# A change to a kernel

A Trainium2 kernel in Tile for eight cores. Each change is traced through the code before it is run; then its result is given, and at the end why.

## The inputs

From the reference program:

~~~python
D_MODEL = 1024
BATCH = 1
SEQ = 512
DEPTH = 2
N_MIXERS = 2
N_A_LAYERS = (DEPTH + 1) // 2
N_B_LAYERS = DEPTH // 2
D_FF = ((8 * D_MODEL // 3 + 127) // 128) * 128
RMS_EPS = 1e-6
A_HEADS = 4
A_DQK = D_MODEL // 8
A_DV = D_MODEL // 4
A_CHUNK = 128
A_CONV = 5
A_QK = 2 * A_HEADS * A_DQK
A_V = A_HEADS * A_DV
A_IN = A_QK + 2 * A_V + 4 * A_HEADS
B_GROUPS = ((128, 1), (512, 4), (2048, 16))
B_HEADS = 16
B_DH = D_MODEL // B_HEADS
B_WIDTH = B_HEADS * B_DH
B_IN = len(B_GROUPS) * 3 * B_WIDTH
kernel_name = "hybrid_mlstm_dilated_macaron"
_drawn_inputs = setup_float32
def setup_float32(seed: int = 0) -> dict:
    key = jax.random.key(0)
    ks = iter(jax.random.split(key, 24))
    f32 = jnp.float32
    def nrm(shape, scale):
        return jax.random.normal(next(ks), shape, f32) * scale
    def gain(shape):
        return 1.0 + nrm(shape, 0.05)
    x = nrm((BATCH, SEQ, D_MODEL), 1.0)
    norm_ffn1 = gain((DEPTH, D_MODEL))
    ffn1_gate = nrm((DEPTH, D_MODEL, D_FF), D_MODEL ** -0.5)
    ffn1_up = nrm((DEPTH, D_MODEL, D_FF), D_MODEL ** -0.5)
    ffn1_down = nrm((DEPTH, D_FF, D_MODEL), D_FF ** -0.5)
    norm_mix = gain((DEPTH, D_MODEL))
    a_w_in = nrm((N_A_LAYERS, D_MODEL, A_IN), D_MODEL ** -0.5)
    a_conv_w = nrm((N_A_LAYERS, A_CONV, A_QK), A_CONV ** -0.5)
    a_conv_b = nrm((N_A_LAYERS, A_QK), 0.02)
    ig_b = nrm((N_A_LAYERS, 2, A_HEADS), 0.1)
    fg_b = jnp.linspace(3.0, 6.0, A_HEADS, dtype=f32) + nrm((N_A_LAYERS, 2, A_HEADS), 0.1)
    a_gate_b = jnp.stack([ig_b[:, 0], fg_b[:, 0], ig_b[:, 1], fg_b[:, 1]], axis=1).reshape(N_A_LAYERS, 4 * A_HEADS)
    a_head_g = gain((N_A_LAYERS, A_V))
    a_w_out = nrm((N_A_LAYERS, A_V, D_MODEL), A_V ** -0.5)
    b_w_in = nrm((N_B_LAYERS, D_MODEL, B_IN), D_MODEL ** -0.5)
    b_w_out = nrm((N_B_LAYERS, B_WIDTH, D_MODEL), B_WIDTH ** -0.5)
    norm_ffn2 = gain((DEPTH, D_MODEL))
    ffn2_gate = nrm((DEPTH, D_MODEL, D_FF), D_MODEL ** -0.5)
    ffn2_up = nrm((DEPTH, D_MODEL, D_FF), D_MODEL ** -0.5)
    ffn2_down = nrm((DEPTH, D_FF, D_MODEL), D_FF ** -0.5)
    norm_final = gain((D_MODEL,))
    return {"x": x, "norm_ffn1": norm_ffn1, "ffn1_gate": ffn1_gate, "ffn1_up": ffn1_up,
            "ffn1_down": ffn1_down, "norm_mix": norm_mix, "a_w_in": a_w_in,
            "a_conv_w": a_conv_w, "a_conv_b": a_conv_b, "a_gate_b": a_gate_b,
            "a_head_g": a_head_g, "a_w_out": a_w_out, "b_w_in": b_w_in, "b_w_out": b_w_out,
            "norm_ffn2": norm_ffn2, "ffn2_gate": ffn2_gate, "ffn2_up": ffn2_up,
            "ffn2_down": ffn2_down, "norm_final": norm_final}
def setup_float32(seed=0):
    import zlib
    import numpy as np
    out = dict(_drawn_inputs(seed))
    spreads = {}
    factors = {'a_conv_b': 6.294}
    for name, (base, spread) in spreads.items():
        noise = np.random.default_rng([zlib.crc32(name.encode()), seed]).standard_normal(out[name].shape)
        drawn = base * np.exp(spread * noise) if base else spread * noise
        out[name] = __import__('jax').numpy.asarray(drawn.astype(out[name].dtype))
    for name, factor in factors.items():
        out[name] = (out[name] * factor).astype(out[name].dtype)
    return out
def setup_inputs():
    return {k: jnp.asarray(v).astype(jnp.bfloat16) for k, v in setup_float32(0).items()}
~~~

## The kernel

This version passes the check below. Parts that the changes do not touch are left out, as marked.

~~~python
import numpy as np
import ml_dtypes
from concourse import mybir
import concourse.bass as bass
from concourse.masks import make_identity
AF = mybir.ActivationFunctionType
ALU = mybir.AluOpType
BF = mybir.dt.bfloat16
F32 = mybir.dt.float32
I32 = mybir.dt.int32
CORES = ("core_a", "core_b", "hbm")
GROUPS = [list(range(8))]
D, FF, SEQ = 1024, 352, 512
EPS = 1e-6
MT = [(0, 128), (128, 128), (256, 96)]
# ... lines 16 to 26 left out
def _tables():
    rel = np.zeros((128, 4, 576), np.float32)
    c, k = np.arange(64), np.arange(128)
    for hf in range(2):
        for pair in range(2):
            q = rel[:, 2 * hf + pair]
            n = hf * 64 + c
            for x in range(2):
# ... lines 35 to 42 left out
                own = np.concatenate([hf * 256 + 4 * c + j for j in cls])
# ... lines 44 to 60 left out
def kernel(tc, ins, outs):
# ... lines 62 to 68 left out
    with ExitStack() as st:
# ... lines 70 to 75 left out
        def bank(name, dt=F32):
            return pp.tile([128, 512 if dt == F32 else 1024], dt, name=name, tag="bank")
# ... lines 78 to 82 left out
        ident = cst.tile([128, 128], BF, name="ident")
# ... lines 84 to 88 left out
        onesf = cst.tile([128, 128], F32, name="onesf")
        nc.vector.memset(onesf[:], 1.0)
        phase = ExitStack()
        ph = phase.enter_context(tc.sbuf_pool(name="ph0", bufs=2))
# ... lines 93 to 103 left out
        for nm in ("norm_ffn1", "norm_mix", "norm_ffn2", "norm_final"):
            l = 1 if nm == "norm_final" else 2
            src = ins[nm][:].rearrange("(c p) -> c p", p=128) if l == 1 else ins[nm][:, :].rearrange("l (c p) -> (l c) p", p=128)
# ... lines 107 to 110 left out
        mark = {}
# ... lines 112 to 116 left out
        def load_ffn(nm, l, after=None, between=None):
            ds = []
            g = wp.tile([128, 8, FF], BF, name="wg", bufs=2)
            u = wp.tile([128, 8, FF], BF, name="wu", bufs=2)
            d = wp.tile([128, 3, D], BF, name="wd", bufs=2)
            ds.append(nc.sync.dma_start(out=g[:], in_=ins[nm + "_gate"][l].rearrange("(c p) f -> p c f", p=128)))
            ds.append(nc.sync.dma_start(out=u[:], in_=ins[nm + "_up"][l].rearrange("(c p) f -> p c f", p=128)))
            if between is not None:
                between()
            ds.append(nc.sync.dma_start(out=d[:, 0:2, :], in_=ins[nm + "_down"][l, 0:256, :].rearrange("(c p) f -> p c f", p=128)))
            ds.append(nc.sync.dma_start(out=d[:96, 2, :], in_=ins[nm + "_down"][l, 256:352, :]))
            if after is not None:
                for d_ in ds:
                    gate(d_, after)
            return g, u, d
# ... lines 132 to 134 left out
        half = pid % 2
        xo_in = cst.tile([64, D], BF, name="xo_in")
        for hf in range(2):
            nc.sync.dma_start(out=xo_in[hf * 32:(hf + 1) * 32, :], in_=x[0, bass.ds(pid * 32 + hf * 256, 32), :])
        a2a = [[xp.tile([128, 8, 256], BF, name=f"a2a{i}_{hf}") for hf in range(2)] for i in range(2)]
        ag = [xp.tile([128, 2, 8, 8, 32], BF, name=f"ag{i}") for i in range(2)]
        rsg = [xp.tile([128, 2, 8, 32], F32, name=f"rsg{i}") for i in range(2)]
        shared = [t[:] for p in a2a for t in p] + [t[:] for t in ag] + [t[:] for t in rsg]
        cc = st.enter_context(tc.collective(replica_groups=GROUPS, shared_outs=shared, sems=34))
        ag = [ag[0], ag[1], ag[0], ag[1], ag[0]]
        rsg = [rsg[0], rsg[1], rsg[0], rsg[1], rsg[0]]
        fin = ag[1][:].rearrange("p h r c t -> p (h r c t)").rearrange("p (r f) -> p r f", r=8)
        sems = iter(cc.sems)
        def bcast(o, i, **kw):
            s = next(sems)
            inc = cc.remote_dma_broadcast_einops(o, i, remote_sem=s, **kw)
            cc.wait_inc(s, inc, acquire=[o])
# ... lines 152 to 155 left out
        def gain(nm, i=0):
            o = goff[nm, i]
            return gT[:, o:o + 8]
# ... lines 159 to 174 left out
        def rsqrt_col(dst, vh, t):
            nc.vector.tensor_scalar(dst.bitcast(I32), vh.bitcast(I32), -0.5, float(0x5EF759DF), ALU.mult, ALU.add)
            for _ in range(2):
                nc.vector.scalar_tensor_tensor(t, dst, vh, dst, ALU.mult, ALU.mult)
                nc.vector.scalar_tensor_tensor(dst, t, 1.5, dst, ALU.subtract, ALU.mult)
        h0 = [ph.tile([128, 8, 256], BF, name="h0", bufs=2) for _ in range(2)]
        g1 = gain("norm_ffn1", 0)
        def norm0(hf):
            ss = wk.tile([128, 2], F32, name="ss0")
            for i in range(2):
                sq = ph.tile([128, D], BF, name="sq0")
# ... lines 186 to 194 left out
            for i in range(2):
# ... lines 196 to 198 left out
                pt = bank("pt", BF)
# ... lines 200 to 222 left out
        hg = cst.tile([128, 256], BF, name="hg")
# ... lines 224 to 227 left out
        wvo = wp.tile([128, 8, 512], BF, name="wvo")
# ... lines 229 to 232 left out
        wao = wp.tile([128, 2, D], BF, name="wao")
# ... lines 234 to 239 left out
        def load_b(pieces):
            for n in pieces:
                g, i = n // 3, n % 3
                dst = wbv[:, :, g, :] if i == 2 else wbq[:, :, 2 * g + i, :]
# ... lines 244 to 272 left out
        def glu(dst, g, u, rs, shape, first=None):
            src = g
            if rs is not None:
# ... lines 276 to 278 left out
                if first is not None:
                    after(m_, first)
                src = gs[:]
            sg = wk.tile(shape, F32, name="sg")
            nc.scalar.activation(sg[:], src, AF.Silu)
            return nc.vector.tensor_tensor(dst, sg[:], u, ALU.mult)
        def ffn(rhs, w, hf, rs=None, mid=None):
            wg, wu, wd = w
            ps = bank2("psg")
            for m in range(2):
                for gi, ww in enumerate((wg, wu)):
                    o = ps[:, m * 512 + gi * 256:m * 512 + gi * 256 + 256]
                    for c in range(8):
                        mark["ffn"] = nc.tensor.matmul(o, lhsT=ww[:, c, m * 128:(m + 1) * 128], rhs=rhs(hf, c), start=c == 0, stop=c == 7)
            pv = ps[:].rearrange("p (m g t) -> p g m t", m=2, g=2)
            a01 = wk.tile([128, 2, 256], BF, name="a01", bufs=2)
            ga = glu(a01[:], pv[:, 0], pv[:, 1], rs, [128, 2, 256])
            if mid is not None:
                mid()
            ps = bank("psg2")
            for gi, ww in enumerate((wg, wu)):
                for c in range(8):
                    nc.tensor.matmul(ps[:96, gi * 256:gi * 256 + 256], lhsT=ww[:, c, 256:352], rhs=rhs(hf, c), start=c == 0, stop=c == 7)
            a2 = wk.tile([96, 256], BF, name="a2", bufs=2)
            glu(a2[:], ps[:96, 0:256], ps[:96, 256:512], None if rs is None else rs[0:96], [96, 256], ga)
            acts = [a01[:, 0, :], a01[:, 1, :], a2[:]]
            stage = wk.tile([128, 8, 8, 32], BF, name="stage", bufs=2)
            for pair in range(2):
                pss_ = [bank("psd") for _ in range(2)]
                for ms_ in ((0, 1), (2,)):
                    for k in range(2):
                        for cc_ in range(2):
                            c = 4 * pair + 2 * k + cc_
                            for m in ms_:
                                mm = MT[m][1]
                                nc.tensor.matmul(pss_[k][:, cc_ * 256:(cc_ + 1) * 256], lhsT=wd[:mm, m, c * 128:(c + 1) * 128], rhs=acts[m], start=m == 0 and cc_ == 0, stop=m == 2 and cc_ == 1)
                for k in range(2):
                    put(stage, 2 * pair + k, pss_[k], k)
            return stage
        def proj_out(wo, yT, nk=1):
            stage = wk.tile([128, 8, 8, 32], BF, name="stage", bufs=2)
            for c2 in range(4):
                ps = bank("psd")
                for cc_ in range(2):
                    c = 2 * c2 + cc_
                    for k in range(nk):
                        nc.tensor.matmul(ps[:, cc_ * 256:(cc_ + 1) * 256], lhsT=wo[:, k, c * 128:(c + 1) * 128], rhs=yT[:, k, :], start=k == 0, stop=k == nk - 1)
                put(stage, c2, ps, c2 % 2)
            return stage
        rown = [None, None]
        def rms_own(hf):
            sq = wk.tile([128, 256], BF, name="sq")
            nc.scalar.activation(sq[:], xo[hf][:], AF.Square)
            pss = bank("pss")
            for c in range(8):
                nc.tensor.matmul(pss[:, 0:32], lhsT=ones[:], rhs=sq[:, c * 32:(c + 1) * 32], start=c == 0, stop=c == 7)
            ms = wk.tile([128, 32], F32, name="ms")
            nc.vector.tensor_scalar(ms[:], pss[:, 0:32], 0.5 / D, 0.5 * EPS, ALU.mult, ALU.add)
            rs = wk.tile([128, 32], F32, name="rs", bufs=4)
            rt = wk.tile([128, 32], F32, name="rt")
            rsqrt_half(rs[:], ms[:], rt[:])
            rown[hf] = rs
            return rs
        def scaled(hf, g, dt):
            xg = wk.tile([128, 256], dt, name="xg")
            nc.vector.tensor_tensor(xg[:].rearrange("p (c t) -> p c t", c=8), xo[hf][:].rearrange("p (c t) -> p c t", c=8), g.unsqueeze(2).to_broadcast([128, 8, 32]), ALU.mult)
            return xg
        def norm_own(hf, g):
            xg = scaled(hf, g, F32)
            rs = rms_own(hf)
            h = wk.tile([128, 256], BF, name="hown")
            nc.vector.tensor_tensor(h[:].rearrange("p (c t) -> p c t", c=8), xg[:].rearrange("p (c t) -> p c t", c=8), rs[:].unsqueeze(1).to_broadcast([128, 8, 32]), ALU.mult)
            return h
        nx = [0, 0]
        def a2a_send(hf, stage):
            buf = a2a[nx[hf] % 2][hf]
            nx[hf] += 1
            bcast(buf[:], stage[:].rearrange("p s c t -> p s (c t)"), rearrange="R p S f -> S p R f")
            return buf
        def reduce_x(hf, buf, scale, senders=range(8), rs=None):
            ps = bank("psr")
            for r in senders:
                nc.tensor.matmul(ps[:, 0:256], lhsT=ident[:], rhs=buf[:, r, :], start=r == senders[0], stop=r == senders[-1])
            src = ps[:, 0:256]
            if rs is not None:
                t = wk.tile([128, 256], F32, name="xr", bufs=1)
                nc.vector.tensor_tensor(t[:].rearrange("p (c t) -> p c t", c=8), src.rearrange("p (c t) -> p c t", c=8), rs[:].unsqueeze(1).to_broadcast([128, 8, 32]), ALU.mult)
                src = t[:]
            nc.vector.scalar_tensor_tensor(xo[hf][:], src, scale, xo[hf][:], ALU.mult, ALU.add)
        def finish_x(hf, g, i):
            xg = scaled(hf, g, BF)
            bcast(ag[i][:, hf].rearrange("p r c t -> p r (c t)"), xg[:], repeat="R p f -> S p R f")
            rs = rms_own(hf)
            bcast(rsg[i][:, hf], rs[:], repeat="R p f -> S p R f")
        def exchange(hf, stage, scale, g, i, rs=None):
            with tc.high_priority():
                reduce_x(hf, a2a_send(hf, stage), scale, rs=rs)
                finish_x(hf, g, i)
        class Pending:
            def __init__(self, hf, buf, scale, rs, g, i):
                self.hf, self.buf, self.scale, self.rs, self.g, self.i = hf, buf, scale, rs, g, i
            def reduce(self):
                hf = self.hf
                self.ps = ps = bank("psr")
                for r in range(8):
                    nc.tensor.matmul(ps[:, 0:256], lhsT=ident[:], rhs=self.buf[:, r, :], start=r == 0, stop=r == 7)
                src = ps[:, 0:256]
                if self.rs is not None:
                    t = wk.tile([128, 256], F32, name="xr", bufs=1)
                    nc.vector.tensor_tensor(t[:].rearrange("p (c t) -> p c t", c=8), src.rearrange("p (c t) -> p c t", c=8), self.rs[:].unsqueeze(1).to_broadcast([128, 8, 32]), ALU.mult)
                    src = t[:]
                nc.vector.scalar_tensor_tensor(xo[hf][:], src, self.scale, xo[hf][:], ALU.mult, ALU.add)
                xg = scaled(hf, self.g, BF)
                if self.i is None:
                    self.xg = xg
                    self.sq = wk.tile([128, 256], BF, name="sq")
                    nc.scalar.activation(self.sq[:], xo[hf][:], AF.Square)
                    return
                bcast(ag[self.i][:, hf].rearrange("p r c t -> p r (c t)"), xg[:], repeat="R p f -> S p R f")
                self.sq = wk.tile([128, 256], BF, name="sq")
                nc.scalar.activation(self.sq[:], xo[hf][:], AF.Square)
            def norm(self):
                if self.i is None:
                    return self.final()
                pss = self.ps[:, 256:288]
                for c in range(8):
                    nc.tensor.matmul(pss, lhsT=ones[:], rhs=self.sq[:, c * 32:(c + 1) * 32], start=c == 0, stop=c == 7)
# ... lines 406 to 408 left out
                nc.vector.tensor_scalar(ms[:], pss, 0.5 / D, 0.5 * EPS, ALU.mult, ALU.add)
                rsqrt_half(rs[:], ms[:], rt[:])
                rown[self.hf] = rs
                bcast(rsg[self.i][:, self.hf], rs[:], repeat="R p f -> S p R f")
            def final(self):
# ... lines 414 to 416 left out
                for q in range(2):
                    for c in range(8):
                        nc.tensor.matmul(pss[32 * q:32 * q + 32], lhsT=self.sq[:, c * 32:(c + 1) * 32], rhs=ones[:, 0:1], start=c == 0, stop=c == 7)
                ms = wk.tile([128, 3], F32, name="msf")
                r = slice(p0, p0 + 64)
                nc.vector.tensor_scalar(ms[r, 0:1], pss, 0.5 / D, 0.5 * EPS, ALU.mult, ALU.add)
                rsqrt_col(ms[r, 1:2], ms[r, 0:1], ms[r, 2:3])
                pt = bank("pft", BF)
                for c in range(8):
                    pr = p0 + 32 * (c // 4)
                    nc.tensor.transpose(pt[pr:pr + 32, (c % 4) * 128:(c % 4 + 1) * 128], self.xg[:, c * 32:(c + 1) * 32], ident[:])
                ot = wk.tile([128, 512], BF, name="ot")
                nc.vector.tensor_scalar(ot[r], pt[r, 0:512], ms[r, 1:2], None, ALU.mult)
                bcast(fin[r], ot[r], repeat="R p f -> S p R f")
            def store(self):
                p0 = 64 * self.hf
                orow = out[0].rearrange("(h r t) d -> h t r d", h=2, r=8)[self.hf]
                for q in range(2):
                    for k in range(2):
                        (nc.sync, nc.scalar)[k].dma_start(out=orow[:, 4 * k:4 * k + 4, q * 512:(q + 1) * 512], in_=fin[p0 + 32 * q:p0 + 32 * q + 32, 4 * k:4 * k + 4])
        def ffn_placed(i, w, hf, pend):
            wg, wu, wd = w
            H = ag[i]
            rs = norm_of(i, hf)
            def gate_up(m, rb):
                m0, mm = MT[m]
# ... lines 443 to 449 stand in the diff
                nc.scalar.activation(sg[:mm], gs[:mm], AF.Silu)
                a = wk.tile([128, 256], BF, name=f"act{m}")
                def last():
                    nc.vector.tensor_tensor(a[:mm], sg[:mm], ps[:mm, 256:512], ALU.mult)
                return a, last
            acts = [None] * 3
            acts[2], f = gate_up(2, rs)
            f()
            acts[0], f = gate_up(0, rs)
            if pend is not None:
                pend.reduce()
# ... lines 461 to 463 left out
            if pend is not None:
                pend.norm()
            stage = wk.tile([128, 8, 8, 32], BF, name="stage", bufs=2)
            pd = [bank2("psd2") for _ in range(2)]
            for ms_ in ((2, 0), (1,)):
                for pair in range(2):
                    for k in range(2):
                        for cc_ in range(2):
                            c = 4 * pair + 2 * k + cc_
                            for m in ms_:
                                mm = MT[m][1]
                                nc.tensor.matmul(pd[pair][:, (2 * k + cc_) * 256:(2 * k + cc_ + 1) * 256], lhsT=wd[:mm, m, c * 128:(c + 1) * 128], rhs=acts[m][:mm], start=m == 2 and cc_ == 0, stop=m == 1 and cc_ == 1)
            for pair in range(2):
                for k in range(2):
                    o = stage[:, :, 4 * pair + 2 * k:4 * pair + 2 * k + 2, :].rearrange("p s c t -> p c s t")
# ... lines 479 to 481 left out
                    else:
                        nc.scalar.copy(o, i_)
            return stage
        def norm_of(i, hf):
            return rsg[i][:, hf].rearrange("p r t -> p (r t)")
        def rhs_of(t):
            return lambda hf, c: t[:, hf, :, c, :]
        def natural(t):
            hn = ph.tile([128, 8, 512], BF, name="hn", bufs=1)
            for hf in range(2):
                nc.vector.tensor_copy(hn[:, :, hf * 256:(hf + 1) * 256].rearrange("p c (r t) -> p r c t", r=8), t[:, hf])
            return hn
        def rhs0(hf, c):
            return h0[hf][:, c, :]
        exchange(0, ffn(rhs0, w1, 0, None, lambda: (norm0(1), residual(), setup_conv())), 0.5, gain("norm_mix", 0), 0)
        buf1 = a2a_send(1, ffn(rhs0, w1, 1))
        phase.close()
        ph = phase.enter_context(tc.sbuf_pool(name="phA", bufs=2, reuse_waits="tile"))
        H = ag[0]
        own, oth = half * 256, 256 - half * 256
        def rows(t, d_, first):
            if d_ == 0:
                return t[0:1, bass.ds(own if first else oth, 256)]
            return t[32:33, bass.ds(oth if first else own, 256)][:, ::-1]
# ... lines 506 to 514 left out
            nc.gpsimd.memset(t[:, 0:2], 0.0)
            nc.gpsimd.memset(t[:, 514:516], 0.0)
        v1 = ph.tile([128, 4, 257], BF, name="v1", bufs=1)
        nc.gpsimd.memset(v1[:, :, 256:257], 1.0)
        go = ph.tile([128, 4, 256], F32, name="go", bufs=1)
        rcol = ph.tile([128, 8], F32, name="rcol", bufs=1)
        Mr = ph.tile([33, 512], BF, name="Mr", bufs=1)
        Mo = ph.tile([33, 256], BF, name="Mo", bufs=1)
        qT = ph.tile([128, 256], BF, name="qT", bufs=1)
        kT = ph.tile([128, 512], BF, name="kT", bufs=1)
        acol = ph.tile([128, 2, 4], F32, name="acol", bufs=1)
        fl = ph.tile([128, 2, 2], F32, name="fl", bufs=1)
        E = [ph.tile([128, 4, 256], F32, name=f"E{d_}", bufs=1) for d_ in range(2)]
        P = [ph.tile([128, 4, 256], BF, name=f"P{d_}", bufs=1) for d_ in range(2)]
        Bc, ac, an, fo = tf, ir, ab, mn
        stage = wk.tile([128, 8, 8, 32], BF, name="stage", bufs=2)
        gat = bank("gat")
        pqk = [bank2("pqk") for _ in range(2)]
        tw = slice(0, 2)
        def gates_mm(hf):
            for c in range(8):
                nc.tensor.matmul(gat[:97, hf * 256:(hf + 1) * 256], lhsT=wgt[:, c, :], rhs=H[:, hf, :, c, :], start=c == 0, stop=c == 7)
        def gates_ev(hf):
            hs = slice(hf * 256, (hf + 1) * 256)
            rv = slice(256 - hf * 256, 512 - hf * 256)
            nc.vector.tensor_tensor(gs[:, hs], gat[:97, hs], norm_of(0, hf)[0:97], ALU.mult)
            nc.scalar.activation(tf[:, hs], gs[0:33, hs], AF.Tanh, scale=0.5, bias=gbh[:])
            sides = ((0, hs, slice(None)), (32, rv, slice(None, None, -1)))
            for p, dst, o in sides:
                nc.gpsimd.tensor_scalar(ir[p:p + 1, dst][:, o], gs[64 + p:65 + p, hs], gbc[64 + p:65 + p, :], None, ALU.add)
            for p, dst, o in sides:
                nc.vector.tensor_scalar(mn[p:p + 1, dst][:, o], gs[p:p + 1, hs], gbc[p:p + 1, :], 0.0, ALU.add, ALU.min)
            for p, dst, o in sides:
                nc.vector.scalar_tensor_tensor(ab[p:p + 1, dst][:, o], tf[p:p + 1, hs], -1.0, tf[p:p + 1, hs], ALU.mult, ALU.max)
        def qk_mm(i, hf):
            for c in range(8):
                mm = nc.tensor.matmul(pqk[i][:, hf * 256:(hf + 1) * 256], lhsT=wqk[:, c, i, :], rhs=H[:, hf, :, c, :], start=c == 0, stop=c == 7)
            return mm
        def qk_ev(i, hf):
            nc.vector.tensor_tensor(pad[i][:, 2 + hf * 256:258 + hf * 256], pqk[i][:, hf * 256:(hf + 1) * 256], norm_of(0, hf), ALU.mult)
        def nat(hf):
            hn = ph.tile([128, 8, 256], BF, name="hn")
            nc.vector.tensor_copy(hn[:].rearrange("p c (r t) -> p r c t", r=8), H[:, hf])
            return hn
        def rcol_of(hf):
            pr = bank("prc")
            for b in range(2):
                nc.tensor.matmul(pr[:, b:b + 1], lhsT=norm_of(0, hf)[0:1, b * 128:(b + 1) * 128], rhs=onesf[0:1, 0:1], start=True, stop=True)
            r_ = rcol[:, 4 * hf:4 * hf + 4]
            nc.vector.tensor_copy(r_[:, 0:2], pr[:, 0:2])
            nc.vector.tensor_scalar(r_[:, 2:4], r_[:, 0:2], 0.5, None, ALU.mult)
        def vo_mm(hf, hn, b):
            ps = bank("psv")
# ... lines 568 to 573 stand in the diff
            nc.vector.tensor_scalar(v1[:, bass.ds(slot + b, 1), 0:256], ps[:, 0:256].unsqueeze(1), r_[:, b:b + 1], None, ALU.mult)
            g_ = go[:, 2 * hf + b, :]
            nc.scalar.activation(g_, ps[:, 256:512], AF.Tanh, scale=r_[:, 2 + b:3 + b])
            nc.gpsimd.tensor_scalar(g_, g_, 0.5, 0.5, ALU.mult, ALU.add)
            nc.gpsimd.tensor_tensor(g_, g_, hg[:], ALU.mult)
        def conv_mm(i):
            pc = bank2("pcv")
            for j in range(5):
                nc.tensor.matmul(pc[:, 0:512], lhsT=dg[:, 5 * i + j, :], rhs=pad[i][:, j:j + 512], start=j == 0, stop=False)
            nc.tensor.matmul(pc[:, 0:512], lhsT=cb[:, i, :], rhs=onesr[0:1, :], start=False, stop=True)
            return pc
        def conv_act(dst, pc, o):
            th = ph.tile([128, 256], F32, name="th", bufs=3)
            src = pc[:, bass.ds(o, 256)]
            nc.scalar.activation(th[:], src, AF.Tanh, scale=0.5)
            return lambda: nc.vector.scalar_tensor_tensor(dst, th[:], 1.0, src, ALU.add, ALU.mult)
        ET = mybir.EngineType
        with tc.manual_schedule(engines={ET.PE, ET.Activation, ET.DVE}):
# ... lines 592 to 595 left out
            reduce_x(1, buf1, 0.5)
            xg1 = scaled(1, gain("norm_mix", 0), BF)
            bcast(ag[0][:, 1].rearrange("p r c t -> p r (c t)"), xg1[:], repeat="R p f -> S p R f")
            hn0 = nat(0)
            qk_mm(1, 0)
            rs1 = rms_own(1)
            bcast(rsg[0][:, 1], rs1[:], repeat="R p f -> S p R f")
            qk_ev(1, 0)
            rcol_of(0)
            ps0 = vo_mm(0, hn0, 0)
            vo_ev(0, ps0, 0)
            gates_mm(1)
            qk_mm(0, 1)
            mark["A"] = qk_mm(1, 1)
            gates_ev(1)
            nc.scalar.activation(ab[:], ab[:], AF.Ln, scale=0.5, bias=halfc[:])
            qk_ev(0, 1)
# ... lines 613 to 640 stand in the diff
                r = slice(32 * d_, 32 * d_ + 1)
                nc.tensor.matmul(psM[d_][:, 0:256], lhsT=onesr[r, 0:128], rhs=Mo[r, :], start=True, stop=True)
                for b in range(4):
                    nc.tensor.matmul(pcol[d_][:, b:b + 1], lhsT=an[r, b * 128:(b + 1) * 128], rhs=onesf[r, 0:1], start=True, stop=True)
# ... lines 645 to 653 stand in the diff
                nc.vector.tensor_tensor(X[:, 0:256], m, tri[:, d_, :], ALU.add)
# ... lines 655 to 731 stand in the diff
        for n, g in ((1, gain("norm_ffn1", 1)), (2, gain("norm_mix", 1))):
            for hf in range(2):
                rs_own = rown[hf]
                with tc.manual_schedule(engines=PLACED):
# ... lines 736 to 742 stand in the diff
        rel = ph.tile([128, 4, 576], BF, name="rel", bufs=1)
        gate(nc.sync.dma_start(out=rel[:].rearrange("p a b -> p (a b)"), in_=rel_d[:, :]), mark["rel"])
        H = ag[3]
        rcb = [ph.tile([128, 4], F32, name=f"rcb{hf}", bufs=1) for hf in range(2)]
        qt = [[ph.tile([128, 4, 64], BF, name=f"qt{g}_{hf}", bufs=1) for hf in range(2)] for g in range(3)]
        kt = [ph.tile([128, 512], BF, name=f"kt{g}", bufs=1) for g in range(3)]
        kedge = ph.tile([128, 2, 64], BF, name="kedge", bufs=1)
        v0 = ph.tile([128, 4, 128], BF, name="v0", bufs=1)
        vedge = ph.tile([64, 2, 128], BF, name="vedge", bufs=1)
        HC = [ph.tile([128, 8, 256], BF, name=f"hc{hf}", bufs=1) for hf in range(2)]
        HE = [ph.tile([128, 8, 64], BF, name=f"he{hf}", bufs=1) for hf in range(2)]
        rrow = [ph.tile([1, 256], F32, name=f"rrow{hf}", bufs=1) for hf in range(2)]
        v12 = ph.tile([128, 4, 256], BF, name="v12", bufs=1)
        def qk_pair(hf, items):
            ps = bank("psq")
            for n, (g, i) in enumerate(items):
                for c in range(8):
                    mm_ = nc.tensor.matmul(ps[:, n * 256:(n + 1) * 256], lhsT=wbq[:, c, 2 * g + i, :], rhs=H[:, hf, :, c, :], start=c == 0, stop=c == 7)
            mark.setdefault("B", mm_)
            rs = norm_of(3, hf)
            rj = rs.rearrange("p (n j) -> p j n", j=4)
            for n, (g, i) in enumerate(items):
                src = ps[:, n * 256:(n + 1) * 256]
                sj = src.rearrange("p (n j) -> p j n", j=4)
                if i == 0:
                    nc.vector.scalar_tensor_tensor(qt[g][hf][:], sj, slp[:, 2:3], rj, ALU.mult, ALU.mult)
                elif g == 0:
# ... lines 770 to 772 left out
                    e_ = slice(192, 256) if hf == 0 else slice(0, 64)
                    nc.vector.tensor_tensor(kedge[:, hf, :], src[:, e_], rs[:, e_], ALU.mult)
# ... lines 775 to 778 left out
        def by_class(hf):
            for j in range(4):
                k = j if hf == 0 else j ^ 1
                (nc.vector if j < 2 else nc.gpsimd).tensor_copy(
                    HC[hf][:, :, k * 64:(k + 1) * 64].rearrange("p c (r m) -> p r c m", r=8),
                    H[:, hf].rearrange("p r c (m j) -> p r c m j", j=4)[:, :, :, :, j],
                )
            nc.gpsimd.tensor_copy(HE[hf][:].rearrange("p c (r t) -> p r c t", r=2), H[:, hf, 6:8] if hf == 0 else H[:, hf, 0:2])
        def cols(hf):
            ps = bank("prc")
# ... lines 789 to 791 left out
            nc.scalar.copy(d_, row.rearrange("p (n a x) -> p a x n", a=2, x=2))
            for b in range(2):
                nc.tensor.matmul(ps[:, b:b + 1], lhsT=rrow[hf][:, b * 128:(b + 1) * 128], rhs=onesf[0:1, 0:1], start=True, stop=True)
            nc.tensor.matmul(ps[0:64, 2:3], lhsT=row[:, 192:256] if hf == 0 else row[:, 0:64], rhs=onesf[0:1, 0:1], start=True, stop=True)
            nc.vector.tensor_copy(rcb[hf][:, 0:2], ps[:, 0:2])
            nc.vector.tensor_copy(rcb[hf][0:64, 2:3], ps[0:64, 2:3])
        def v_block(hf, pair):
            ps = bank("psv")
            for c in range(8):
                nc.tensor.matmul(ps[:, 0:384], lhsT=HC[hf][:, c, pair * 128:(pair + 1) * 128], rhs=wbv[:, c, :, :], start=c == 0, stop=c == 7)
            nc.scalar.activation(v0[:, 2 * hf + pair, :], ps[:, 0:128], AF.Copy, scale=rcb[hf][:, pair:pair + 1])
            for x in range(2):
                r = slice(64 * x, 64 * x + 64)
                nc.scalar.activation(v12[r, 2 * pair + (hf ^ x), :], ps[r, 128:384], AF.Copy, scale=rcb[hf][r, pair:pair + 1])
        def v_edge(hf):
            ps = bank("psv")
            for c in range(8):
                nc.tensor.matmul(ps[0:64, 0:128], lhsT=HE[hf][:, c, :], rhs=wbv[:, c, 0, :], start=c == 0, stop=c == 7)
            nc.scalar.activation(vedge[:, hf, :], ps[0:64, 0:128], AF.Copy, scale=rcb[hf][0:64, 2:3])
        live = {}
        def scores(step):
            hf, pair, hh = step // 4, step // 2 % 2, step % 2
            hs = slice(64 * hh, 64 * hh + 64)
# ... lines 815 to 825 left out
            nc.vector.tensor_tensor_reduce(sc[:], pa[:, o:o + 576], rel[:, 2 * hf + pair, :], slp[:, hh:hh + 1], 3.0e38, ALU.add, ALU.min, mx[:, 0:1])
            e = ph.tile([128, 576], BF, name="e", bufs=3)
            nc.scalar.activation(e[:], sc[:], AF.Exp, bias=mx[:, 0:1], scale=-1.0, accum_out=mx[:, 1:2])
            live[step] = [mx, e, None]
        def turn(step):
            hf = step // 4
            mx, e, _ = live[step]
            pt = bank("pet", BF)
            for i, o in enumerate((0, 128, 256, 320, 448)):
                nc.tensor.transpose(pt[:, i * 128:(i + 1) * 128], e[:, o:o + 128], ident[:])
# ... lines 836 to 841 left out
        yTs = [None, None]
# ... lines 843 to 859 left out
        def finish(hf, pair):
            if pair == 0:
                yTs[hf] = ph.tile([128, 256], BF, name="yTb")
            pt = bank("pyt", BF)
# ... lines 864 to 870 left out
        with tc.manual_schedule(engines=PLACED):
# ... lines 872 to 923 left out
        with tc.manual_schedule(engines=PLACED):
# ... lines 925 to 935 left out
~~~

## The check

Each version is built for the chip and then run in the instruction-level simulator with its race detector on. The run must end, and the outputs must be finite and agree with the reference within bounds. A version can fail by a data race, a semaphore race, a deadlock, NaN or inf, wrong values, a read of memory that it has not written, or a refusal by the build. The simulator fills memory that was never written with NaN and refuses most reads of bytes that still belong to an earlier tile. Tile gives a tile its slot at its first write; tiles of one tag take their slots in the order in which the code first writes them, while other ready work may be reordered; a deadlock over slots is found when the kernel is built.

## Change 1, to the kernel above

~~~diff
--- before.py
+++ after.py
@@ -443,7 +443,8 @@
                 ps = bank("psg1")
                 for gi, ww in enumerate((wg, wu)):
                     for c in range(8):
-                        mark["ffn"] = nc.tensor.matmul(ps[:mm, gi * 256:gi * 256 + 256], lhsT=ww[:, c, m0:m0 + mm], rhs=H[:, hf, :, c, :], start=c == 0, stop=c == 7)
+                        mark["ffn"] = mm_ = nc.tensor.matmul(ps[:mm, gi * 256:gi * 256 + 256], lhsT=ww[:, c, m0:m0 + mm], rhs=H[:, hf, :, c, :], start=c == 0, stop=c == 7)
+                mark.setdefault("F", mm_)
                 gs = wk.tile([128, 256], F32, name="gs")
                 nc.vector.tensor_tensor(gs[:mm], ps[:mm, 0:256], rs[0:mm], ALU.mult)
                 sg = wk.tile([128, 256], F32, name="sg")
@@ -568,6 +569,20 @@
             for c in range(8):
                 nc.tensor.matmul(ps[:], lhsT=hn[:, c, b * 128:(b + 1) * 128], rhs=wvo[:, c, :], start=c == 0, stop=c == 7)
             return ps
+        def v_mm(hf, hn, o):
+            ps = bank("psv")
+            for b in range(2):
+                for c in range(8):
+                    nc.tensor.matmul(ps[:, b * 256:(b + 1) * 256], lhsT=hn[:, c, b * 128:(b + 1) * 128], rhs=wvo[:, c, o:o + 256], start=c == 0, stop=c == 7)
+            return ps
+        def v_ev(hf, src, b):
+            slot = half * 2 if hf == 0 else 2 - half * 2
+            nc.vector.tensor_scalar(v1[:, bass.ds(slot + b, 1), 0:256], src.unsqueeze(1), rcol[:, 4 * hf + b:4 * hf + b + 1], None, ALU.mult)
+        def o_ev(hf, src, b):
+            g_ = go[:, 2 * hf + b, :]
+            nc.scalar.activation(g_, src, AF.Tanh, scale=rcol[:, 4 * hf + 2 + b:4 * hf + 3 + b])
+            nc.gpsimd.tensor_scalar(g_, g_, 0.5, 0.5, ALU.mult, ALU.add)
+            nc.gpsimd.tensor_tensor(g_, g_, hg[:], ALU.mult)
         def vo_ev(hf, ps, b):
             slot = half * 2 if hf == 0 else 2 - half * 2
             r_ = rcol[:, 4 * hf:4 * hf + 4]
@@ -613,28 +628,26 @@
             qk_ev(1, 1)
             hn1 = nat(1)
             ps1 = vo_mm(0, hn0, 1)
+            rcol_of(1)
             pcq = conv_mm(0)
             pck = conv_mm(1)
-            pv1 = [vo_mm(1, hn1, 0)]
+            pv = v_mm(1, hn1, 0)
             nc.vector.tensor_tensor_scan(Bc[:], mn[:], ab[:], 0.0, ALU.add, ALU.add)
             nc.vector.tensor_tensor(ac[:], ir[:], Bc[:], ALU.subtract)
-            vo_ev(0, ps1, 1)
+            nc.vector.tensor_tensor_scan(Mr[:], ac[:], ac[:], 0.0, ALU.max, ALU.max)
             fq = conv_act(qT[:], pcq, own)
-            nc.vector.tensor_tensor_scan(Mr[:], ac[:], ac[:], 0.0, ALU.max, ALU.max)
             for d_ in range(2):
                 p = 32 * d_
                 nc.scalar.copy(an[p:p + 1, 0:256], rows(ac, d_, True))
                 nc.scalar.activation(an[p:p + 1, 256:512], rows(ac, d_, False), AF.Identity, bias=slp[p:p + 1, 3:4])
+            fk0 = conv_act(kT[:, 0:256], pck, own)
+            fk1 = conv_act(kT[:, 256:512], pck, oth)
             for d_ in range(2):
                 nc.vector.tensor_copy(Mo[32 * d_:32 * d_ + 1, :], rows(Mr, d_, True))
-            fk0 = conv_act(kT[:, 0:256], pck, own)
-            fk1 = conv_act(kT[:, 256:512], pck, oth)
+                nc.gpsimd.tensor_tensor(fo[32 * d_:32 * d_ + 1, 0:256], rows(Mr, d_, True), rows(Bc, d_, True), ALU.add)
             fq()
             fk0()
             fk1()
-            for d_ in range(2):
-                nc.gpsimd.tensor_tensor(fo[32 * d_:32 * d_ + 1, 0:256], rows(Mr, d_, True), rows(Bc, d_, True), ALU.add)
-            rcol_of(1)
             psM = [bank("psM") for _ in range(2)]
             pcol = [psM[d_][:, 256:264] for d_ in range(2)]
             for d_ in range(2):
@@ -645,9 +658,14 @@
             pS = bank2("pS")
             for sb in range(4):
                 nc.tensor.matmul(pS[:, sb * 256:(sb + 1) * 256], lhsT=kT[:, sb * 128:(sb + 1) * 128], rhs=qT[:], start=True, stop=True)
-            pv1.append(vo_mm(1, hn1, 1))
+            for d_ in range(2):
+                r = slice(32 * d_, 32 * d_ + 1)
+                for b in range(2):
+                    nc.tensor.matmul(pck[:, 512 + 2 * d_ + b:513 + 2 * d_ + b], lhsT=fo[r, b * 128:(b + 1) * 128], rhs=onesf[r, 0:1], start=True, stop=True)
+            pog = v_mm(1, hn1, 256)
             for d_ in range(2):
                 nc.vector.tensor_copy(acol[:, d_, :], pcol[d_][:, 0:4])
+            Xs = []
             for d_ in range(2):
                 m = psM[d_][:, 0:256]
                 X = ph.tile([128, 384], F32, name="X")
@@ -655,77 +673,95 @@
                 tb = slice(128, 256) if d_ == 0 else slice(0, 128)
                 dm = tri[:, 0, 0:128] if d_ == 0 else tri[:, 1, 128:256]
                 nc.vector.tensor_tensor(X[:, 256:384], m[:, tb], dm, ALU.add)
+                Xs.append((d_, tb, m, X))
+            parts = []
+            for d_, tb, m, X in Xs:
                 for sb, dst, src in ((d_, slice(0, 256), X[:, 0:256]), (2, slice(0, 256), m), (3, slice(0, 256), m), (1 - d_, tb, X[:, 256:384])):
                     nc.scalar.activation(E[d_][:, sb, dst], src, AF.Exp, bias=acol[:, d_, sb:sb + 1], scale=-1.0)
-                    nc.vector.scalar_tensor_tensor(P[d_][:, sb, dst], pS[:, sb * 256:(sb + 1) * 256][:, dst], 0.25 * 128.0 ** -0.5, E[d_][:, sb, dst], ALU.mult, ALU.mult)
-                vo_ev(1, pv1[d_], d_)
+                    parts.append((d_, sb, dst))
+                if d_ == 0:
+                    nc.scalar.activation(fl[:].rearrange("p d b -> p (d b)"), pck[:, 512:516], AF.Exp, scale=-1.0)
+            v_ev(0, ps1[:, 0:256], 1)
+            for b in range(2):
+                v_ev(1, pv[:, b * 256:(b + 1) * 256], b)
+            for d_, sb, dst in parts:
+                nc.vector.scalar_tensor_tensor(P[d_][:, sb, dst], pS[:, sb * 256:(sb + 1) * 256][:, dst], 0.25 * 128.0 ** -0.5, E[d_][:, sb, dst], ALU.mult, ALU.mult)
+            o_ev(0, ps1[:, 256:512], 1)
+            for b in range(2):
+                o_ev(1, pog[:, b * 256:(b + 1) * 256], b)
+            pns = []
             for d_ in range(2):
-                r = slice(32 * d_, 32 * d_ + 1)
-                for b in range(2):
-                    nc.tensor.matmul(pcol[d_][:, 4 + b:5 + b], lhsT=fo[r, b * 128:(b + 1) * 128], rhs=onesf[r, 0:1], start=True, stop=True)
-            for d_ in range(2):
-                nc.scalar.activation(fl[:, d_, :], pcol[d_][:, 4:6], AF.Exp, scale=-1.0)
-            pns = []
-            for tb in range(2):
                 pn = bank2("psN")
-                for d_ in range(2):
+                for tb in range(2):
                     sbs = [0, 1, 2, 3]
                     if tb == d_:
                         sbs.remove(1 - d_)
                     for i, sb in enumerate(sbs):
-                        nc.tensor.matmul(pn[:, d_ * 512:d_ * 512 + 257], lhsT=P[d_][:, sb, tb * 128:(tb + 1) * 128], rhs=v1[:, sb, :], start=i == 0, stop=i == len(sbs) - 1)
-                pns.append(pn[:].rearrange("p (d f) -> p d f", d=2))
-            ys, s2s, rrs, y1s = [], [], [], []
-            for tb in range(2):
-                den = pns[tb][:, :, 256]
+                        nc.tensor.matmul(pn[:, tb * 512:tb * 512 + 257], lhsT=P[d_][:, sb, tb * 128:(tb + 1) * 128], rhs=v1[:, sb, :], start=i == 0, stop=i == len(sbs) - 1)
+                pns.append(pn[:].rearrange("p (t f) -> p t f", t=2))
+            y1s, ys, ybs = [], [], []
+            for d_ in range(2):
+                den = pns[d_][:, :, 256]
                 rr = ph.tile([128, 2], F32, name="rr", bufs=2)
-                nc.vector.scalar_tensor_tensor(rr[:], den, -1.0, fl[:, :, tb], ALU.mult, ALU.max)
+                nc.vector.scalar_tensor_tensor(rr[:], den, -1.0, fl[:, d_, :], ALU.mult, ALU.max)
                 nc.vector.tensor_tensor(rr[:], den, rr[:], ALU.max)
                 nc.vector.reciprocal(rr[:], rr[:])
-                y1 = ph.tile([128, 256], F32, name="y1")
-                nc.scalar.activation(y1[:], pns[tb][:, 0, 0:256], AF.Copy, scale=rr[:, 0:1])
-                rrs.append(rr)
-                y1s.append(y1)
-            s2 = ph.tile([128, 3, 2], F32, name="s2", bufs=1)
+                for tb in range(2):
+                    n_ = pns[d_][:, tb, 0:256]
+                    if d_ == 0:
+                        y1 = ph.tile([128, 256], F32, name="y1")
+                        nc.scalar.activation(y1[:], n_, AF.Copy, scale=rr[:, tb:tb + 1])
+                        y1s.append(y1)
+                    else:
+                        y = ph.tile([128, 256], F32, name="y")
+                        nc.vector.scalar_tensor_tensor(y[:], n_, rr[:, tb:tb + 1], y1s[tb][:], ALU.mult, ALU.add)
+                        ys.append(y)
+            s2 = [ph.tile([128, 3], F32, name=f"s2{tb}", bufs=1) for tb in range(2)]
             for tb in range(2):
-                y = ph.tile([128, 256], F32, name="y")
-                nc.vector.scalar_tensor_tensor(y[:], pns[tb][:, 1, 0:256], rrs[tb][:, 1:2], y1s[tb][:], ALU.mult, ALU.add)
                 sq = ph.tile([128, 256], BF, name="sqy")
-                nc.scalar.activation(sq[:], y[:], AF.Square, accum_out=s2[:, 0, tb:tb + 1])
-                ys.append(y)
+                nc.scalar.activation(sq[:], ys[tb][:], AF.Square, accum_out=s2[tb][:, 0:1])
             for tb in range(2):
-                nc.vector.tensor_scalar(s2[:, 0, tb:tb + 1], s2[:, 0, tb:tb + 1], 0.5 / 256, 0.5 * EPS, ALU.mult, ALU.add)
-                rsqrt_col(s2[:, 1, tb:tb + 1], s2[:, 0, tb:tb + 1], s2[:, 2, tb:tb + 1])
+                nc.vector.tensor_scalar(s2[tb][:, 0:1], s2[tb][:, 0:1], 0.5 / 256, 0.5 * EPS, ALU.mult, ALU.add)
+            for tb in range(2):
+                nc.vector.tensor_scalar(s2[tb][:, 1:2].bitcast(I32), s2[tb][:, 0:1].bitcast(I32), -0.5, float(0x5EF759DF), ALU.mult, ALU.add)
+            for _ in range(2):
+                for tb in range(2):
+                    nc.vector.scalar_tensor_tensor(s2[tb][:, 2:3], s2[tb][:, 1:2], s2[tb][:, 0:1], s2[tb][:, 1:2], ALU.mult, ALU.mult)
+                for tb in range(2):
+                    nc.vector.scalar_tensor_tensor(s2[tb][:, 1:2], s2[tb][:, 2:3], 1.5, s2[tb][:, 1:2], ALU.subtract, ALU.mult)
+            for tb in range(2):
                 yb = ph.tile([128, 256], BF, name="yb")
-                nc.vector.scalar_tensor_tensor(yb[:], ys[tb][:], s2[:, 1, tb:tb + 1], go[:, bass.ds(half * 2 + tb, 1), :].rearrange("p o f -> p (o f)"), ALU.mult, ALU.mult)
+                nc.vector.scalar_tensor_tensor(yb[:], ys[tb][:], s2[tb][:, 1:2], go[:, bass.ds(half * 2 + tb, 1), :].rearrange("p o f -> p (o f)"), ALU.mult, ALU.mult)
+                ybs.append(yb)
+            yTs = []
+            for tb in range(2):
                 pt = bank("pyt", BF)
                 for k in range(2):
-                    nc.tensor.transpose(pt[:, k * 128:(k + 1) * 128], yb[:, k * 128:(k + 1) * 128], ident[:])
+                    nc.tensor.transpose(pt[:, k * 128:(k + 1) * 128], ybs[tb][:, k * 128:(k + 1) * 128], ident[:])
                 yT = ph.tile([128, 2, 128], BF, name="yT", bufs=2)
-                nc.scalar.copy(yT[:], pt[:, 0:256].rearrange("p (k t) -> p k t", k=2))
-                evs = []
+                (nc.scalar.copy if tb == 0 else nc.vector.tensor_copy)(yT[:], pt[:, 0:256].rearrange("p (k t) -> p k t", k=2))
+                yTs.append(yT)
+            for tb in range(2):
                 for c4 in range(2):
                     ps = bank("psd")
                     for c in range(4):
                         for k in range(2):
-                            nc.tensor.matmul(ps[:, c * 128:(c + 1) * 128], lhsT=wao[:, k, (4 * c4 + c) * 128:(4 * c4 + c + 1) * 128], rhs=yT[:, k, :], start=k == 0, stop=k == 1)
-                    evs.append((stage[:, 4 * tb:4 * tb + 4, 4 * c4:4 * c4 + 4, :].rearrange("p s c t -> p c s t"), ps[:].rearrange("p (c s t) -> p c s t", c=4, s=4)))
-                if tb == 0:
-                    nc.scalar.copy(*evs[0])
-                    nc.scalar.copy(*evs[1])
-                else:
-                    nc.vector.tensor_copy(*evs[0])
-                    nc.scalar.copy(*evs[1])
+                            nc.tensor.matmul(ps[:, c * 128:(c + 1) * 128], lhsT=wao[:, k, (4 * c4 + c) * 128:(4 * c4 + c + 1) * 128], rhs=yTs[tb][:, k, :], start=k == 0, stop=k == 1)
+                    (nc.vector.tensor_copy if c4 == 0 else nc.scalar.copy)(
+                        stage[:, 4 * tb:4 * tb + 4, 4 * c4:4 * c4 + 4, :].rearrange("p s c t -> p c s t"),
+                        ps[:].rearrange("p (c s t) -> p c s t", c=4, s=4),
+                    )
+            buf = a2a_send(0, stage)
+            for hf in range(2):
+                reduce_x(hf, buf, 1.0, list(range(hf, 8, 2)))
+                xg = scaled(hf, gain("norm_ffn2", 0), BF)
+                bcast(ag[1][:, hf].rearrange("p r c t -> p r (c t)"), xg[:], repeat="R p f -> S p R f")
+            for hf in range(2):
+                bcast(rsg[1][:, hf], rms_own(hf)[:], repeat="R p f -> S p R f")
         w2 = load_ffn("ffn2", 0, mark["A"])
         load_b(range(9))
         wbo = wp.tile([128, D], BF, name="wbo")
         gate(nc.sync.dma_start(out=wbo[:], in_=ins["b_w_out"][0]), mark["A"])
-        with tc.high_priority():
-            buf = a2a_send(0, stage)
-            for hf in range(2):
-                reduce_x(hf, buf, 1.0, list(range(hf, 8, 2)))
-            for hf in range(2):
-                finish_x(hf, gain("norm_ffn2", 0), 1)
         PLACED = {ET.PE, ET.Activation, ET.DVE}
         pend = None
         w3 = None
@@ -736,7 +772,7 @@
                     stage = ffn_placed(n, w2 if n == 1 else w3, hf, pend)
                 pend = Pending(hf, a2a_send(hf, stage), 0.5, rs_own, g, n + 1)
                 if w3 is None:
-                    w3 = load_ffn("ffn1", 1, mark["ffn"])
+                    w3 = load_ffn("ffn1", 1, mark["F"])
         mark["rel"] = mark["ffn"]
         phase.close()
         ph = phase.enter_context(tc.sbuf_pool(name="phB", bufs=2, reuse_waits="tile"))
~~~

### Trace

1. The diff, hunk by hunk.
 - `gate_up`: adds the name `mm_` and `mark.setdefault("F", mm_)`.
 - New helpers `v_mm`, `v_ev`, `o_ev`: tag `"bank"`, reading `wvo`, `rcol`, `hg` and writing `v1`, `go`.
 - `rcol_of(1)` moves up. `pv = v_mm(1, hn1, 0)` replaces `vo_mm(1, hn1, 0)`. The `Mr` scan, the `fk` activations and the Pool `fo` adds move earlier.
 - The `fo` column matmuls move from `pcol[d_][:, 4 + b]` (bank `psM[d_]`) to `pck[:, 512 + 2 * d_ + b]`. `pog` is added.
 - The Exp and P loops are split. One `fl` activation reads `pck[:, 512:516]`. `ps1` is evacuated later.
 - `pn` is now per direction, `s2` becomes two tiles, and transposes and projections are regrouped.
 - The a2a, reduce and broadcasts move into the manual schedule, before the weight loads.
 - `w3` is gated on `mark["F"]`.

2. `mark["F"]`. The first `ffn_placed(1, w2, 0, None)` calls `gate_up(2, rs)`, which sets "F". `load_ffn("ffn1", 1, mark["F"])` runs after that call, so the key exists. `mark["rel"] = mark["ffn"]` is still assigned. Tile tracks the `wg`/`wu`/`wd` slots separately from this gate.

3. `v_mm`. For b=0, eight matmuls write columns 0:256, then b=1 writes 256:512 of the same bank. The b=1 `start` clears bits over the bank, but group b=0 is already finished and its data stays. `wvo[:, c, o:o + 256]` with o=0 or 256 fits the width of 512. Values go to `v_ev` from o=0 and gates to `o_ev` from o=256, the same split as `vo_ev`. `slot` is 0 or 2 for hf=0 and 2 or 0 for hf=1, so `slot + b` covers all four.

4. `rcol_of(1)` early: is `rsg[0][:, 1]` there? `gates_ev(1)` and `qk_ev(1, 1)` already read `norm_of(0, 1)` earlier in the code, after `bcast(rsg[0][:, 1], ...)`. `rcol` columns 4:8 are written before `v_ev(1, ...)` and `o_ev(1, ...)`.

5. Slots of `"bank2"`. The definition is left out. `pqk` holds two, `pcq` and `pck` take over after the `qk_ev` calls, and `pS` needs `pcq`, released by `fq()`, which stands before `pS`. `pck` is now held until the `fl` Exp. PE order is `pS`, `fo` columns, `pog`, `pn` for d_=0, `pn` for d_=1. With two slots, the first `pn` waits for `fl` and the second for the P products. ACT reaches `fl` after four Exps that need only `acol` and `X`. No wait leads back to a later PE instruction.

6. Slots of `"bank"`. Could the late release of `ps1` close a cycle? Live at `psM`: `ps1`, `pv`, `psM[0]`, `psM[1]`, which is four; the prc tile has gone after its DVE copies. A two-slot pool would already have jammed the earlier version: `pv1[0]`, `psM[0]` and `psM[1]` were live together. Two `bank2` tiles take four of the eight banks, leaving room for four of `bank`; the count itself is unseen. With four, `pog` waits for one release: `pv` after its `v_ev`, `psM` after X and Exps, or `ps1` after `o_ev(0, ...)`. All of those need PE work earlier than `pog` only. Under that count there is no cycle.

7. `fo` aliases `mn`. `scan Bc` reads `mn` first, then Pool writes `fo[0:1, 0:256]` and `fo[32:33, 0:256]`. Tile records the write after read. All operands are SBUF, so Pool is legal. Columns 0:256 cover b=0 and b=1.

8. The `fo` column matmuls, run by hand.
 - d_=0, b=0: `lhsT=fo[0:1, 0:128]`, output `pck[:, 512:513]`. d_=0, b=1: output column 513.
 - d_=1, b=0: `lhsT=fo[32:33, 0:128]`, `rhs=onesf[32:33, 0:1]`, output column 514. d_=1, b=1: column 515.
 Column 512 fp32 is byte 2048, so all four outputs lie in the second bank of `pck`, apart from the convolution in 0:512. The column index 2*d_+b agrees with `"p d b -> p (d b)"`, so the values are right if the writes land.

9. Question: is anything ordering the d_=0 and d_=1 writes? The contraction has one row. An operand starting at partition 0 sits in row tile 0, and one starting at partition 32 in row tile 32; the Trainium skill, in its TensorE page, says the row position follows the operands' start partition and that different row groups run concurrently, starting about 4 ns apart. Its PSUM page says different row tiles must not access one bank at the same time, and that two such writes to one bank and quadrant raise a collision, or give silently wrong sums at 1-2 columns. Here each output is one column wide over all four quadrants.

10. Does a line close it? Both writers are on TensorE, so Tile gives queue order only, which does not suffice across row tiles. Completion in order of matmuls does not keep their bank accesses apart. Between `(d_=0, b=1)` and `(d_=1, b=0)` there is no instruction and no wait: `fo` of both directions may be ready long before. In the earlier version `pcol[0]` and `pcol[1]` lay in separate tiles `psM[0]` and `psM[1]`; the same holds for the `Mo` and `an` matmuls that remain. The change is the first printed place where rows 0 and 32 meet in one bank. Nothing closes this.

11. Remaining places. `fl[:, d_, :]` and `den` `[128, 2]` over tb have equal shapes. `pn` for d_=0 skips sb=1 at tb=0, and for d_=1 skips sb=0 at tb=1, matching the unwritten half of P. `y1s` are two tiles of a two-slot tag, as are `y`, `yb` and `yT`. Both `pyt` tiles are evacuated before `psd` needs more than four slots. The unrolled rsqrt repeats `rsqrt_col`.

12. The exchange. Broadcast count is unchanged: one a2a and four others, each taking its own semaphore, in the same order on all cores. `reduce_x(hf, ...)` takes senders hf, hf+2, and so on. `rms_own` reads `xo` after both reductions and sets `rown`. `bcast` already stood inside the manual schedule earlier.

13. Weighing. Steps 2 to 7, 11 and 12 show no failure, with the count of `bank` slots unseen. Step 10 leaves two TensorE writes, from row tiles 0 and 32, to one bank with nothing to hold them apart. It occurs on every core, and no choice of schedule separates them, as PE order is fixed. The forecast is a PSUM bank conflict at the `fo` matmuls into `pck[:, 512:516]`. What remains open is whether the race check treats those two neighbouring row tiles as concurrent.

Verdict before the run: it fails with a data race (chance of passing: 35 in 100).

### Result

The version failed with a data race.

~~~text
concourse.bass_interp.WorkerRaceCondition: Worker process crashed during simulation: 1 (exit code 1), 2 (exit code 1), 7 (exit code 1), 8 (exit code 1)
Worker 1 raised bass_rust.PsumBankConflict: PSUM bank conflict (core 0): PE WRITE(pcv_759) and the earlier PE WRITE(pcv_759) both use PSUM bank 7, partitions 0-31, and nothing orders them: the earlier instruction is PE instruction #644 and engine PE is only synchronized with PE instructions through #590. PSUM collision: two Tensor Engine matmuls from different row tiles (stationary operands at SBUF partitions 0 and 32, tiling mode 32x128) write the same PSUM bank quadrant (partitions 0-127 and 0-127) without ordering. The PE array runs different row tiles of one tiling mode concurrently; on tr [cut]
Prior Instruction I-821 :  PE Matmult out=[dt.float32@pcv_759_set+513:[[1024, 128], [1, 1]]] in=[dt.float32@onesf_127_set:[[128, 1], [1, 1]], dt.float32@mn_576_set+128:[[512, 1], [1, 128]]] start_tensor_calc=True stop_tensor_calc=True tile_size=(32, 128) tile_position=(0, 0)  layer=timed_kernel
Current Instruction I-822 :  PE Matmult wait:S[Pool_88]>=30 out=[dt.float32@pcv_759_set+514:[[1024, 128], [1, 1]]] in=[dt.float32@onesf_127_set+4096:[[128, 1], [1, 1]], dt.float32@mn_576_set+16384:[[512, 1], [1, 128]]] start_tensor_calc=True stop_tensor_calc=True tile_size=(32, 128) tile_position=(32, 0)  layer=timed_kernel
Prior Instruction Traceback:
File "kernel.py", line 664, in kernel
nc.tensor.matmul(pck[:, 512 + 2 * d_ + b:513 + 2 * d_ + b], lhsT=fo[r, b * 128:(b + 1) * 128], rhs=onesf[r, 0:1], start=True, stop=True)
Current Instruction Traceback:
File "kernel.py", line 664, in kernel
~~~

## Trying a fix

Steps 8 to 10 found it. I-821 is `d_=0, b=1` at offset 513, stationary row 0; I-822 is `d_=1, b=0` at 514, row 32; both write bank 7. I-822's Pool wait orders nothing on PE. Each direction needs its own bank, which `psM[d_]` supplies, as before.

~~~diff
--- before.py
+++ after.py
@@ -662,5 +662,5 @@
                 r = slice(32 * d_, 32 * d_ + 1)
                 for b in range(2):
-                    nc.tensor.matmul(pck[:, 512 + 2 * d_ + b:513 + 2 * d_ + b], lhsT=fo[r, b * 128:(b + 1) * 128], rhs=onesf[r, 0:1], start=True, stop=True)
+                    nc.tensor.matmul(pcol[d_][:, 4 + b:5 + b], lhsT=fo[r, b * 128:(b + 1) * 128], rhs=onesf[r, 0:1], start=True, stop=True)
             pog = v_mm(1, hn1, 256)
             for d_ in range(2):
@@ -680,6 +680,5 @@
                     nc.scalar.activation(E[d_][:, sb, dst], src, AF.Exp, bias=acol[:, d_, sb:sb + 1], scale=-1.0)
                     parts.append((d_, sb, dst))
-                if d_ == 0:
-                    nc.scalar.activation(fl[:].rearrange("p d b -> p (d b)"), pck[:, 512:516], AF.Exp, scale=-1.0)
+                nc.scalar.activation(fl[:, d_, :], pcol[d_][:, 4:6], AF.Exp, scale=-1.0)
             v_ev(0, ps1[:, 0:256], 1)
             for b in range(2):
~~~

`psM[0]` then receives only matmuls from row 0 and `psM[1]` only from row 32, so no bank joins two row tiles. Columns 260 and 261 are free in both. `pck` is released earlier; each `psM[d_]` is held for one more activation, which needs no later PE work, so no slot cycle is expected. The run stopped at the conflict, so a fault in the regrouped output or the moved exchange could still be hidden. Chance of passing: 77 in 100.

The patched version was refused by the build.

~~~text
(TensorCopy: I-798)Source Kernel "test_kernel:timed_kernel"File "kernel.py",line 646 [INTERNAL_ERROR] [NCC_IBIR243] Access pattern out of bounds. Pattern: [[512,1],[-1,256]] - Please open a support ticket at https:/issues/new. You may also be able to obtain more information using the 'XLA_IR_DEBUG' and 'XLA_HLO_DEBUG' environment variables.
~~~

### A second try, on top of the first

The bank conflict is not reported again; the first try's run stopped at a build refusal. The version before reached the simulator, so its build was not refused. Line 646 is `nc.vector.tensor_copy(Mo[...], rows(Mr, d_, True))`. `Mr` is 512 wide, and `[[512,1],[-1,256]]` is its `d_=1` source: `bass.ds(oth, 256)` turned by `[:, ::-1]`, a run backwards from a register-held start. At run time it stays in the row, at 0 to 255 or 256 to 511. Likely the verifier judges it without the register's share; why the kernel before the change passed with this copy is not visible. A repair needs bounds that hold without that: read forwards and turn the static destination, as `gates_ev` does. The `an` and `fo` lines share `rows` and are mended too.

~~~diff
--- before.py
+++ after.py
@@ -504,5 +504,7 @@
             if d_ == 0:
                 return t[0:1, bass.ds(own if first else oth, 256)]
-            return t[32:33, bass.ds(oth if first else own, 256)][:, ::-1]
+            return t[32:33, bass.ds(oth if first else own, 256)]
+        def turned(o, d_):
+            return o if d_ == 0 else o[:, ::-1]
         ab = ph.tile([33, 512], F32, name="ab", bufs=1)
         mn = ph.tile([33, 512], F32, name="mn", bufs=1)
@@ -639,11 +641,11 @@
             for d_ in range(2):
                 p = 32 * d_
-                nc.scalar.copy(an[p:p + 1, 0:256], rows(ac, d_, True))
-                nc.scalar.activation(an[p:p + 1, 256:512], rows(ac, d_, False), AF.Identity, bias=slp[p:p + 1, 3:4])
+                nc.scalar.copy(turned(an[p:p + 1, 0:256], d_), rows(ac, d_, True))
+                nc.scalar.activation(turned(an[p:p + 1, 256:512], d_), rows(ac, d_, False), AF.Identity, bias=slp[p:p + 1, 3:4])
             fk0 = conv_act(kT[:, 0:256], pck, own)
             fk1 = conv_act(kT[:, 256:512], pck, oth)
             for d_ in range(2):
-                nc.vector.tensor_copy(Mo[32 * d_:32 * d_ + 1, :], rows(Mr, d_, True))
-                nc.gpsimd.tensor_tensor(fo[32 * d_:32 * d_ + 1, 0:256], rows(Mr, d_, True), rows(Bc, d_, True), ALU.add)
+                nc.vector.tensor_copy(turned(Mo[32 * d_:32 * d_ + 1, :], d_), rows(Mr, d_, True))
+                nc.gpsimd.tensor_tensor(turned(fo[32 * d_:32 * d_ + 1, 0:256], d_), rows(Mr, d_, True), rows(Bc, d_, True), ALU.add)
             fq()
             fk0()
~~~

Turning the output instead of the input pairs the same elements, so `Mo`, `an` and `fo` hold the same values. All printed register-held reads of `rows` now run forwards, and the backward writes have fixed bounds, as those to `mn` and `ir` do. Risks are a left-out user of `rows`, a refusal resting on something else in the register-held start, and faults in the later exchange that no run has yet reached. Chance of passing: 66 in 100.

The patched version passed the check.

The patched version passed (not run on a chip). It cures the conflict: each `psM[d_]` takes stationary rows of one direction only. "Each direction needs its own bank" is too strong: ordering the two would also do. Given up are the single `fl` activation and the `fo` columns in `pck`. That the verifier leaves out "the register's share" stays a guess; turning only the `Mo` copy was not tried alone, so the `an` and `fo` edits are unproven.

## Why change 1 failed

The rule comes from the message and the Trainium skill's PSUM page: two row tiles must not write one PSUM bank at once, TensorE queue order does not prevent it, and software must order them. Before the change, two live tiles, `psM[0]` and `psM[1]`, gave each direction its own bank. The change put the `fo` columns of both directions into the second bank of `pck`, with stationary operands at partitions 0 and 32.

A chip could be harmed too (not run): the PSUM page gives silently wrong sums at 1-2 fp32 columns.

The build then refused a second thing: the source of the `d_=1` copy into `Mo`, which ran backwards from a register-held start. The verifier has to find an access pattern within its tensor. The runs bear out that forward reads with statically bounded backward writes are accepted. They do not show how the verifier counts the register, nor why the kernel before the change passed with the same copy. The 256 elements of that copy stay inside the row of `Mr` for both values of `half`, so no overrun at run time explains the refusal.

The trace in hindsight. The forecast of the bank conflict was right, and steps 8 to 10 decided it.

Step 10 is false in "there is no instruction and no wait": I-822 carries `wait:S[Pool_88]>=30`. That wait is for Pool's work and orders nothing on PE, so the finding stands.

Step 6 rested on a guess about the unseen count of `bank` slots, and step 5 on the left-out `bank2` definition. It is also false that the four Exps before `fl` "need only `acol` and `X`": those for sb 2 and 3 read `m`, a view of `psM[0]`, though that matmul stands earlier on PE and the step's conclusion holds. The run reached simulation, and the patched version passed, so neither met a slot deadlock. The result also settles step 13's open doubt: the checker treats row tiles 0 and 32 as concurrent.

No step weighed whether the build accepts the `Mo` copy. The refusal appeared only after the first try; the failing version had got past the build to the simulator. The exchange of step 12 is in the patched version, which passed.

To carry over. When small matmul outputs are moved together into one PSUM tile, compare the start partitions of their stationary operands: writes from different row tiles of one tiling mode into one bank and quadrant need a cure such as separate banks, an ordering, or a single matmul, because TensorE queue order does not separate them.
